# A change to a kernel

A Trainium2 kernel in Tile. Each change is traced through the code before it is run; then its result is given, and at the end why.

## The inputs

From the reference program:

~~~python
D_MODEL = 1024
BATCH = 1
SEQ = 256
DEPTH = 2
N_MEM = 256
HEAD_DIM = 64
ROPE_THETA = 500000.0
ROPE_FRACTION = 4
RMS_EPS = 1e-6
NEG_INF = -1e30
TINY = 1e-20
DSA_HEADS = 8
DSA_IDX_HEADS = 8
DSA_IDX_DIM = 32
DSA_TOPK = 256
DSA_QBLOCK = 128
MOBA_HEADS = 8
MOBA_BLOCK = 256
MOBA_TOPK = 3
MOBA_QBLOCK = 32
NSA_HEADS = 16
NSA_GROUPS = 4
NSA_CMP_LEN = 32
NSA_CMP_STRIDE = 16
NSA_SEL_LEN = 64
NSA_SEL_TOPK = 16
NSA_WINDOW = 512
NSA_QBLOCK = 32
NSA_FORCE = 1e4
MEM_HEADS = 4
MEM_HEAD_DIM = 128
D_FF = ((8 * D_MODEL + 3 * 256 - 1) // (3 * 256)) * 256
AB_SIZES = (DSA_HEADS * HEAD_DIM, HEAD_DIM, HEAD_DIM, DSA_IDX_HEADS * DSA_IDX_DIM, DSA_IDX_DIM, DSA_IDX_HEADS, MOBA_HEADS * HEAD_DIM, MOBA_HEADS * HEAD_DIM, MOBA_HEADS * HEAD_DIM)
AB_WIDTH = sum(AB_SIZES)
AB_MIX_WIDTH = (DSA_HEADS + MOBA_HEADS) * HEAD_DIM
C_SIZES = (NSA_HEADS * HEAD_DIM,) + (NSA_GROUPS * HEAD_DIM,) * 6 + (NSA_HEADS * 3,)
C_WIDTH = sum(C_SIZES)
C_MIX_WIDTH = NSA_HEADS * HEAD_DIM
def setup_inputs(seed=0):
    out = dict(first_inputs(seed))
    for name, value in second_inputs(seed + 1).items():
        if name != "x":
            out[name + "_2"] = value
    return out
def setup_inputs(seed=0):
    import zlib
    import numpy as np
    out = dict(_drawn_inputs(seed))
    spreads = {}
    factors = {'norm_mem': 8.0,
     'norm_mem_src': 8.0,
     'dsa_q_norm': 8.0,
     'dsa_k_norm': 8.0,
     'moba_q_norm': 8.0,
     'moba_k_norm': 6.549,
     'nsa_q_norm': 8.0,
     'nsa_kcmp_norm': 8.0,
     'nsa_ksel_norm': 8.0,
     'nsa_kwin_norm': 8.0,
     'nsa_cmp_pos_k': 8.0,
     'mem_q_norm': 8.0,
     'mem_k_norm': 8.0,
     'norm1_g_2': 3.481,
     'pool_scale_2': 8.0,
     'conv_b_2': 14.545,
     'rg_b_r_2': 44.74,
     'rg_b_i_2': 64.0,
     'norm2_g_2': 12.571,
     'router_group_b_2': 28.091,
     'router_expert_b_2': 44.747,
     'norm_f_g_2': 8.164}
    for name, (base, spread) in spreads.items():
        noise = np.random.default_rng([zlib.crc32(name.encode()), seed]).standard_normal(out[name].shape)
        drawn = base * np.exp(spread * noise) if base else spread * noise
        out[name] = jnp.asarray(drawn.astype(out[name].dtype))
    for name, factor in factors.items():
        out[name] = (out[name] * factor).astype(out[name].dtype)
    return out
~~~

## The kernel

This version passes the check below. Parts that the changes do not touch are left out, as marked.

~~~python
import numpy as np
from contextlib import ExitStack
import concourse.bass as bass
import concourse.tile as tile
from concourse import mybir
FT = mybir.dt.float32
FR = mybir.dt.float32r
BF = mybir.dt.bfloat16
I32 = mybir.dt.int32
AF = mybir.ActivationFunctionType
OP = mybir.AluOpType
AX = mybir.AxisListType
S = 256
# ... lines 14 to 20 left out
XW = 5 * S + 16
# ... lines 22 to 48 left out
class Kern:
# ... lines 50 to 52 left out
    RING = (("xt", "xtl"), ("raw1", "raw0"), ("raw1", "raw1")) + tuple(("raw2", f"raw{i}") for i in range(5)) + (
        ("late", "ya"),) + (("raw", "raw"),) * RAW + (("late", "T"), ("late", "r"), ("xt", "xth"), ("xt", "xth"), ("xt", "xtl"),
                                                      ("late", "ga"), ("cp", "x"))
    AHEAD = 2
    extra = {}
    after = None
# ... lines 59 to 119 left out
        return self.tc.issue_after(self.after[e]) if self.after and key[0] not in self.after[2] else NULL
# ... lines 121 to 228 left out
    def norm_tok(self, xf, outs=None):
        nc, V, gain = self.nc, self.nc.vector, self.gain
# ... lines 231 to 233 left out
        for t in range(2):
            if xf is self.xr and self.y:
                self.add_resid(t)
            o = outs[t] if outs else self.wk.tile([128, XW], FT, tag="xs", name="xs", bufs=3)
# ... lines 238 to 240 left out
            elif outs is xf:
                junk = self.wk.tile([128, D + 1], FT, tag="scr", name="scr", bufs=1)
# ... lines 243 to 255 left out
    def begin(self):
# ... lines 257 to 259 left out
        nc, V, gain = self.nc, self.nc.vector, self.gain
# ... lines 261 to 268 left out
        def prep(t):
            o = self.wk.tile([128, XW], FT, tag="xs", name="xs", bufs=3)
# ... lines 271 to 277 left out
        def stat(t):
            junk = self.wk.tile([128, D + 1], FT, tag="scr", name="scr", bufs=1)
# ... lines 280 to 342 left out
        self.after = (*self.evacs, ())
# ... lines 344 to 380 left out
    def head_norm(self, srcs, nh, dh, gain, dst, eps=(EPS, EPS)):
# ... lines 382 to 385 left out
        for t in range(len(srcs)):
            scr = self.wk.tile([128, 512], FT, tag="hsc", name="hsc", bufs=1)
# ... lines 388 to 394 left out
    def rope(self, dst, nh, dh, tab):
        nc = self.nc
        rot = dh // 4
        hf = rot // 2
        C, Sg = self.rt[tab]
        for t in range(2):
            dv = dst[t].rearrange("p (h d) -> p h d", h=nh)[:, :, :rot]
            t1 = self.wk.tile([128, 128], FT, tag="rp1", name="rp1", bufs=2)
            t2 = self.wk.tile([128, 128], FT, tag="rp2", name="rp2", bufs=2)
# ... lines 404 to 406 left out
            nc.vector.tensor_tensor(v2[:, :, :hf], dv[:, :, hf:], Sg[:, t, None, :hf].to_broadcast([128, nh, hf]), op=OP.mult)
            nc.vector.tensor_tensor(v2[:, :, hf:], dv[:, :, :hf], Sg[:, t, None, hf:].to_broadcast([128, nh, hf]), op=OP.mult)
# ... lines 409 to 429 left out
    def stack_q(self, src, nh, dst, ts=(0, 1), wait=0.0, scale=None):
        nc = self.nc
        def one(t, s_, h0, m):
            st = self.wk.tile([128, 8, 2, 64], FR, tag="stk", name="stq", bufs=2)[:, :m]
            sv = s_[:, h0 * 64:(h0 + m) * 64].rearrange("p (h d) -> p h d", h=m)
# ... lines 435 to 444 left out
                        nc.tensor.transpose(self.fr(b)[:, k * 128:(k + 1) * 128], st[:, q + k].rearrange("p r d -> p (r d)"), self.identr)
                    self.evac(dst(h0 + q)[:, :, t * 128:(t + 1) * 128], b.rearrange("p (k n) -> p k n", k=4))
            if wait:
                self.later(wait, T)
            else:
                T()
        for t, s_ in zip(ts, src):
            for h0 in range(0, nh, 8):
                one(t, s_, h0, min(8, nh - h0))
    def stack_k(self, src, nh, dst):
        nc = self.nc
        for t in range(2):
            for h0 in range(0, nh, 4):
                m = min(4, nh - h0)
                st = self.wk.tile([128, 4, 4, 64], FR, tag="stk", name="stk", bufs=2)[:, :m]
                sv = src[t][:, h0 * 64:(h0 + m) * 64].rearrange("p (h d) -> p h d", h=m)
                for r in range(2):
                    nc.scalar.activation(st[:, :, r, :], sv, AF.Copy)
                for r in range(2):
                    nc.vector.tensor_tensor(st[:, :, 2 + r, :], sv, st[:, :, 0, :], op=OP.subtract)
                for j in range(2):
                    b = self.bank("kT")
                    for k in range(m):
                        nc.tensor.transpose(self.fr(b)[:, k * 128:(k + 1) * 128],
                                            st[:, k, 2 * j:2 * j + 2].rearrange("p r d -> p (r d)"), self.identr)
                    self.evac(dst(j)[:, h0:h0 + m, t * 128:(t + 1) * 128], b[:, :m * 128].rearrange("p (k n) -> p k n", k=m))
    def consts(self):
        nc, a, cp, V = self.nc, self.a, self.cp, self.nc.vector
        self.x = cp.tile([128, 2, D + 1], FT, tag="x", name="x")
        self.xr = [self.x[:, t, :] for t in range(2)]
        nc.sync.dma_start(self.x[:, 0, :D], a["x"][0][0:128, :])
        self.load_gain()
        self.preload(1)
        nc.sync.dma_start(self.x[:, 1, :D], a["x"][0][128:256, :])
        self.preload(2)
        pi_ = cp.tile([128, 2], I32, name="pi_")
        nc.sync.dma_start(pi_, a["positions"].rearrange("b (t p) -> p (b t)", p=128))
        hp = self.hp = self.wk.tile([128, XW], FT, tag="xs", name="hp", bufs=3)[:, :1024]
        src = a["head_gains"]
        nc.sync.dma_start(hp, bass.AP(tensor=src.tensor, offset=src.offset, ap=[[0, 128], [1, 1024]]) if not self.dry else NULL)
        V.memset(self.x[:, :, D:], 0.032)
        self.mhalf = cp.tile([128, 16], FT, name="mhalf")
        V.memset(self.mhalf, -0.5)
        self.warm = cp.tile([128, 1], FT, name="warm")
        nc.scalar.activation(self.warm, self.mhalf[:, :1], AF.Copy)
        jp = self.jp = cp.tile([128, 128], I32, name="jp")
        nc.gpsimd.iota(jp, pattern=[[1, 128]], base=0, channel_multiplier=-1)
        self.ident = cp.tile([128, 128], FT, name="ident")
        V.tensor_scalar(self.ident, jp, 0.0, None, op0=OP.is_equal)
        self.pi_ = pi_
        self.xs0 = self.begin()
    def consts2(self):
        nc, a, cp, V, jp = self.nc, self.a, self.cp, self.nc.vector, self.jp
        self.identb = cp.tile([128, 128], BF, name="identb")
        V.tensor_scalar(self.identb, jp, 0.0, None, op0=OP.is_equal)
        self.identr = cp.tile([128, 128], FR, name="identr")
        V.tensor_copy(self.identr, self.ident)
        self.diag01 = cp.tile([128, 128], FT, name="diag01")
        V.tensor_scalar(self.diag01, jp, 0.0, None, op0=OP.is_le)
        self.caus1 = cp.tile([128, 256], FT, name="caus1")
        V.memset(self.caus1[:, :128], 0.0)
        self.diagf = self.caus1[:, 128:]
        V.tensor_scalar(self.diagf, jp, 0.0, NEG, op0=OP.is_gt, op1=OP.mult)
        self.diagb = cp.tile([128, 128], BF, name="diagb")
        V.tensor_copy(self.diagb, self.diagf)
        if not self.dry:
            self.prefetch(3)
        with self.tc.issue_after(self.last_lo):
            self.rope_base(self.pi_)
            self.tables("ab")
            self.tables("nsa")
            self.mgk = [self.mem_gain(i) for i in range(2)]
        self.rwt = cp.tile([128, KT, 21], FT, name="rwt")
        self.rb = cp.tile([128, 20], FT, name="rb")
        nc.sync.dma_start(self.rwt, a["router_w"])
        src = a["router_b"]
        nc.sync.dma_start(self.rb, bass.AP(tensor=src.tensor, offset=src.offset, ap=[[0, 128], [1, 20]]) if not self.dry else NULL)
    HG = ("dsa_q_norm", "dsa_k_norm", "moba_q_norm", "moba_k_norm", "nsa_q_norm", "nsa_kcmp_norm",
          "nsa_ksel_norm", "nsa_kwin_norm")
    def hgain(self, n):
# ... lines 525 to 531 stand in the diff
            Sg = cp.tile([128, 2, 2 * hf], FT, tag=f"rS{name}", name=f"rS{name}")
            gb = lambda c: g[:, None, c:c + hf].to_broadcast([128, 2, hf])
            c_, s_ = cs[:, :, o:o + hf], sn[:, :, o:o + hf]
            if g is None:
                V.tensor_copy(C[:, :, :hf], c_)
                V.tensor_copy(C[:, :, hf:], c_)
                V.tensor_scalar(Sg[:, :, :hf], s_, -1.0, None, op0=OP.mult)
                V.tensor_copy(Sg[:, :, hf:], s_)
            else:
                V.tensor_tensor(C[:, :, :hf], c_, gb(0), op=OP.mult)
                V.tensor_tensor(C[:, :, hf:], c_, gb(hf), op=OP.mult)
                V.scalar_tensor_tensor(Sg[:, :, :hf], s_, -1.0, gb(hf), op0=OP.mult, op1=OP.mult)
                V.tensor_tensor(Sg[:, :, hf:], s_, gb(0), op=OP.mult)
            self.rt[name] = (C, Sg)
        def kgain(name, q, k, keep=16):
            g = cp.tile([128, 64], FT, tag=f"g{name}", name=f"g{name}")
            V.scalar_tensor_tensor(g, self.hgain(k), 0.125, self.hgain(q), op0=OP.mult, op1=OP.mult)
            if keep:
                V.memset(g[:, :keep], 1.0)
                k8 = cp.tile([128, 16], FT, tag="k8", name=f"k8{name}")
                V.tensor_scalar(k8, self.hgain(k)[:, :16], 0.125, None, op0=OP.mult)
                tab(name, k8)
            self.kg[name] = g
        if which == "ab":
            self.rt, self.kg = {}, {}
            tab("idx", None, 8, 4)
            kgain("ka", "dsa_q_norm", "dsa_k_norm")
            tab("qa", self.hgain("dsa_q_norm"))
            kgain("kb", "moba_q_norm", "moba_k_norm")
            tab("qb", self.hgain("moba_q_norm"))
        elif which == "nsa":
            kgain("kc", "nsa_q_norm", "nsa_kcmp_norm", 0)
            kgain("ks", "nsa_q_norm", "nsa_ksel_norm")
            kgain("kw", "nsa_q_norm", "nsa_kwin_norm")
            tab("qn", self.hgain("nsa_q_norm"))
    GAINS = (("norm_mix", 0), ("norm_mem_src", 0), ("norm_mem", 0), ("norm_mem_src", 1), ("norm_ffn", 0), ("norm_mix", 1),
             ("norm_mem", 1), ("norm_ffn", 1), ("norm1_g_2", 0), ("norm_f_g_2", None))
    def load_gain(self):
        name, i = self.GAINS[self.n_gain]
        self.n_gain += 1
        src = self.a[name] if i is None else self.a[name][i]
        g = self.gain = self.gp.tile([128, D], FT, tag="gain", name="gain")
# ... lines 574 to 580 stand in the diff
        V.tensor_copy(pf, pi_)
        fr = cp.tile([128, NF], FT, name="fr")
        col = 0
        for half, rot in ((8, 16), (4, 8)):
            for i in range(half):
                nc.gpsimd.memset(fr[:, col:col + 1], float(np.float32(THETA ** (-(i * 2.0 / rot)))))
                col += 1
        ang, k, r = (self.wk.tile([128, 128], FT, tag=f"rp{i}", name="ra", bufs=2)[:, :2 * NF].rearrange("p (t n) -> p t n", t=2)
                     for i in (1, 2, 1))
        for t in range(2):
            V.tensor_scalar(ang[:, t, :], fr, pf[:, t:t + 1], None, op0=OP.mult)
        MAGIC = 12582912.0
        V.tensor_scalar(k, ang, float(1.0 / (2 * np.pi)), MAGIC, op0=OP.mult, op1=OP.add)
        V.tensor_scalar(k, k, MAGIC, None, op0=OP.subtract)
        c1 = 6.28125
        rem = 2 * np.pi - c1
        c2 = float((np.array(rem, np.float32).view(np.int32) & np.int32(-4096)).view(np.float32))
        c3 = float(np.float32(rem - c2))
        for c in (c1, c2, c3):
            V.scalar_tensor_tensor(r, k, -c, ang if c == c1 else r, op0=OP.mult, op1=OP.add)
        PI = 3.1415925
        V.tensor_scalar(r, r, PI, -PI, op0=OP.min, op1=OP.max)
        self.sn, self.cs = w("sn"), w("cs")
        V.tensor_scalar(k, r, -1.0, None, op0=OP.mult)
        V.tensor_tensor(k, k, r, op=OP.min)
        V.tensor_scalar(k, k, float(np.pi / 2), None, op0=OP.add)
        nc.scalar.activation(self.sn, r, AF.Sin)
        nc.scalar.activation(self.cs, k, AF.Sin)
    def pipe(self, units, f1=0.65, f2=0.65):
        n = len(units)
        for s in range(n + 3):
            if s < n:
                units[s].s()
            if 0 <= s - 1 < n:
                units[s - 1].a2()
            self.fill(f1)
            if 0 <= s - 2 < n:
                units[s - 2].b()
            self.fill(f2)
            if 0 <= s - 3 < n:
                units[s - 3].c()
    def out_filler(self, name, y, OTh, OTl):
        h = [[] for _ in range(4)]
        def gen(c, ts):
            return self.outp(y[0], lambda k: OTh[:, 2 * c + k, :], lambda k: OTl[:, 2 * c + k, :],
                             name, (0,), 256 * c, 2, c == 0, c == 3, ts, h[c])
        def add(c):
            self.fillers.append(gen(c, (0, 1) if c < 2 else (0,)))
            if c == 3:
                self.fillers += [gen(2, (1,)), gen(3, (1,))]
        return add
    def mixer_ab(self):
        nc, at = self.nc, self.at
        xs = self.xs0
        rss, hes = self.rss, self.hes
        done = self.done
        kvi = at.tile([128, 2, 424], FT, name="kvi")
        idxT = [at.tile([128, S], FT, tag="PT", name="idxT", bufs=4) for _ in range(3)]
        dup = at.tile([128, 2, 128], FT, tag="P", name="dup", bufs=3)
        kaT = at.tile([128, 2, 1, S], FR, name="kaT")
        def epi_idx(t, b):
            nc.scalar.activation(kvi[:, t, :], b[:, :424], AF.Copy, scale=rss[t])
            if t == 0:
                return
            ak = [kvi[:, t, 0:64] for t in range(2)]
            ix = [kvi[:, t, 128:416] for t in range(2)]
            self.rope(ix, 9, 32, "idx")
            for t in range(2):
                nc.vector.tensor_copy(dup[:, t, 0:128].rearrange("p (r w) -> p r w", r=4), self.rep(kvi[:, t, 384:416], 4, 32))
            self.head_norm(ak, 1, 64, self.kg["ka"], ak)
            self.rope(ak, 1, 64, "ka")
        def idx_T():
            for t in range(2):
                b = self.bank("iT")
                tr = nc.tensor.transpose
                tr(b[:, 0:128], kvi[:, t, 128:256], self.ident)
                tr(b[:, 128:256], kvi[:, t, 256:384], self.ident)
                tr(b[:, 256:384], dup[:, t, 0:128], self.ident)
                for j in range(3):
                    self.evac(idxT[j][:, t * 128:(t + 1) * 128], b[:, j * 128:(j + 1) * 128])
        xT = self.first_proj(xs, "h0", [("ab_w_in", (0,), 512, 424)], epi_idx)
        qaT = at.tile([128, 8, S], FR, name="qaT")
        qbT = at.tile([128, 8, S], FR, name="qbT")
        kbT = at.tile([128, 2, 8, S], FR, name="kbT")
        vb = at.tile([128, 2, 512], FT, name="vb")
        def qk_epi(name, gain, fn):
            def epi(banks):
                tmp = self.wk.tile([128, XW], FT, tag="xs", name="qktmp", bufs=3)[:, :D].rearrange("p (t n) -> p t n", t=2)
                d = [tmp[:, t, :] for t in range(2)]
                self.head_norm([b[:, :512] for b in banks], 8, 64, gain, d, hes)
                self.rope(d, 8, 64, name)
                def T():
                    fn(d)
                    done.add(name)
                self.later(6.0, T)
            return epi
        def v_epi(dst, name):
            def epi(banks):
                for t in range(2):
                    nc.scalar.activation(dst[:, t, :], banks[t][:, :512], AF.Copy, scale=rss[t])
                done.add(name)
            return epi
        F = self.fillers
        F.append(self.proj_x(xT, "ab_w_in", (0,), 0, 512, qk_epi("qa", None, lambda d: self.stack_q(d, 8, lambda h: qaT[:, h:h + 4]))))
        F.append(self.proj_x(xT, "ab_w_in", (0,), 936, 512, qk_epi("qb", None, lambda d: self.stack_q(d, 8, lambda h: qbT[:, h:h + 4]))))
        F.append(self.proj_x(xT, "ab_w_in", (0,), 1448, 512, qk_epi("kb", self.kg["kb"], lambda d: self.stack_k(d, 8, lambda j: kbT[:, j]))))
        F.append(self.proj_x(xT, "ab_w_in", (0,), 1960, 512, v_epi(vb, "vb")))
        self.fill(6.0)
        idx_T()
        self.mem_T(0)
        self.stack_k([kvi[:, t, 0:64] for t in range(2)], 1, lambda j: kaT[:, j])
# ... lines 692 to 694 left out
        for t in (1, 0):
            N = 256 if t else 128
            for h0 in range(4):
# ... lines 698 to 701 left out
                rl = self.wk.tile([128, D + 1], FT, tag="scr", name="rl", bufs=1)
# ... lines 703 to 804 left out
    def mixer_nsa(self):
# ... lines 806 to 829 left out
        cT = [self.wk.tile([128, XW], FR, tag="xs", name="cT", bufs=3) for _ in range(2)]
# ... lines 831 to 877 left out
        def k_norm_T(srcs, br, name, eps=(EPS, EPS)):
            d = [self.wk.tile([128, 256], FT, tag="kn", name="knt", bufs=4) for t in range(2)]
# ... lines 880 to 900 left out
        def q_epi(o):
            def epi(banks):
                tmp = self.wk.tile([128, XW], FT, tag="xs", name="nqt", bufs=3)[:, :D].rearrange("p (t n) -> p t n", t=2)
# ... lines 904 to 970 left out
        class Unit:
# ... lines 972 to 988 left out
                u.P = at.tile([128, 2, 256], FT, tag="P", name="P", bufs=3)
                nc.vector.tensor_reduce(u.nm, bv, axis=AX.X, op=OP.max, negate=True)
                for r in range(2):
                    nc.scalar.activation(u.P[:, r, :N], bv[:, r, :], AF.Exp, bias=u.nm[:, r:r + 1], accum_out=u.sm[:, r:r + 1])
            def a2(u):
                nc.vector.reciprocal(u.sm, u.sm)
                nc.vector.tensor_tensor(u.sm, u.sm, gts[:, u.t, 3 * u.h + 1:3 * u.h + 3], op=OP.mult)
                for r, eng in enumerate((nc.vector, nc.gpsimd)):
                    eng.tensor_scalar(u.P[:, r, :u.N], u.P[:, r, :u.N], u.sm[:, r:r + 1], None, op0=OP.mult)
            def b(u):
                if u.t == 0:
                    PTs[u.h] = K.wk.tile([128, XW], FT, tag="xs", name="PT", bufs=3)[:, :768].rearrange("p (r n) -> p r n", r=2)
                pt = PTs[u.h]
                b = K.bank("PT")
                nk = u.N // 128
                for r in range(2):
                    for k in range(nk):
                        c = r * u.N + k * 128
                        nc.tensor.transpose(b[:, c:c + 128], u.P[:, r, k * 128:(k + 1) * 128], K.ident)
                K.tick(0.22 * nk)
                bv = b[:, :2 * u.N].rearrange("p (r n) -> p r n", r=2)
                if u.t == 0:
                    nc.scalar.activation(pt[:, :, 0:128], bv, AF.Copy)
                else:
                    nc.scalar.activation(pt[:, 0, 128:384], bv[:, 0, :], AF.Copy)
                    nc.vector.tensor_copy(pt[:, 1, 128:384], bv[:, 1, :])
            def c(u):
                if not (u.e and u.t):
                    return
                K.need("v")
                K.need("vc")
                pt, pc = (PTs.pop(u.h - 1), PTs.pop(u.h)), PCs.pop(u.p)
                O = K.bank("O")
                gs = slice(u.g * 64, u.g * 64 + 64)
                es = [slice(0, 64), slice(64, 128)]
                for e in range(2):
                    K.mm(O[es[e], 0:256], vcS[:15, u.g, :], pc[:15, e, :], True, False)
                for k in range(2):
                    for r, v in enumerate((vs, vw)):
                        for e in range(2):
                            if k == 0:
                                K.mm(O[es[e], 0:256], v[:, 0, gs], pt[e][:, r, 0:256], False, False)
                            else:
                                K.mm(O[es[e], 128:256], v[:, 1, gs], pt[e][:, r, 256:384], False, r == 1)
                K.tick(2.0)
                nc.scalar.activation(OTh[:, u.p, :], O[:, :256], AF.Copy)
                nc.vector.tensor_tensor(OTl[:, u.p, :], O[:, :256], OTh[:, u.p, :], op=OP.subtract)
                if u.p % 2:
                    if not y:
                        y.append(K.new_y())
                    out_fill(u.p // 2)
        units = []
        for p in range(8):
            units.append(Cmp(p))
            for e in range(2):
                units += [Unit(2 * p + e, 0), Unit(2 * p + e, 1)]
        out_fill = self.out_filler("nsa_w_out", y, OTh, OTl)
        F.append(self.kv_late[1])
        self.pipe(units, 0.26, 0.26)
        self.fill_all()
        self.resid(y[0])
        self.run_after(self.kv_late[2])
    def need(self, name):
        while name not in self.done:
            if self.fillers:
                self.fill(0.5)
            elif self.defer:
                self.flush()
            else:
                raise RuntimeError(name)
    def rep(self, ap, n, w):
        return ap[:, None, :].to_broadcast([128, n, w])
    def mem_T(self, i):
        V = self.nc.vector
        ms = []
        for t in range(2):
            m = self.wk.tile([128, XW], FT, tag="xs", name="memx", bufs=3)
            self.nc.sync.dma_start(m[:, :D], self.a["mem"][0][t * 128:(t + 1) * 128, :])
            V.memset(m[:, D:D + 1], 0.032)
            ms.append(m)
# ... lines 1069 to 1075 stand in the diff
        nc, mp, V = self.nc, self.mp, self.nc.vector
        kmT = mp.tile([128, 4, S], FT, tag="kmT", name="kmT", bufs=1)
        vm = mp.tile([128, 2, 512], FT, tag="vm", name="vm", bufs=1)
        self.kv = (kmT, vm)
        gk = self.mgk[i]
        hi, lo = self.memT
        def piece(c):
            wh, wl = self.wget("mem_w_kv", (i,), 0, 8, 256 * c, 256)
            b = self.bank("kv")
            for t in range(2):
                ts_ = slice(t * 128, (t + 1) * 128)
                for k in range(8):
                    self.mm3(b[:, t * 256:(t + 1) * 256], hi[:, k, ts_], lo[:, k, ts_], wh[:, k, :], wl[:, k, :], k == 0, k == 7)
                    if k % 4 == 3:
                        yield 1.3
            bs = [b[:, t * 256:(t + 1) * 256] for t in range(2)]
            if c >= 2:
                nc.scalar.activation(vm[:, :, 256 * (c - 2):256 * (c - 1)], b.rearrange("p (t n) -> p t n", t=2), AF.Copy)
                self.done.add(f"mkv{i}{c}")
                return
            d = [self.wk.tile([128, 256], FT, tag="kn", name="mkt", bufs=4) for t in range(2)]
            self.head_norm(bs, 2, 128, gk, d)
            def T():
                b = self.bank("kmT")
                for h in range(2):
                    for t in range(2):
                        o = h * 256 + t * 128
                        nc.tensor.transpose(b[:, o:o + 128], d[t][:, h * 128:(h + 1) * 128], self.ident)
                self.evac(kmT[:, 2 * c:2 * c + 2, :], b.rearrange("p (h n) -> p h n", h=2))
                self.done.add(f"mkv{i}{c}")
            self.later(4.0, T)
        return [piece(c) for c in range(4)]
    def mem_attn(self, i):
        nc, at, K = self.nc, self.at, self
        xs = self.begin()
        hes = self.hes
        qT = at.tile([128, 4, S], FT, tag="qmT", name="qmT", bufs=1)
        def q_epi(t, b):
            d = at.tile([128, 512], FT, tag="mq", name="mq", bufs=2)
            self.head_norm([b], 4, 128, None, [d], hes[t:])
            def T():
                b = self.bank("tT")
                for k in range(4):
                    nc.tensor.transpose(b[:, k * 128:(k + 1) * 128], d[:, k * 128:(k + 1) * 128], self.ident)
                self.evac(qT[:, :, t * 128:(t + 1) * 128], b.rearrange("p (k n) -> p k n", k=4))
                self.done.add(f"mq{i}{t}")
            self.later(5.0, T)
        self.first_proj(xs, "hm", [("mem_w_q", (i,), 0, 512)], q_epi)
        if i == 0:
            with self.tc.issue_after(self.evacs[0]), self.tc.issue_after(self.evacs[1]):
                self.mem_T(1)
        for c in range(4):
            self.need(f"mkv{i}{c}")
        kmT, vm = self.kv
        y = []
        OTh = at.tile([128, 4, S], FR, tag="mOh", name="mOh", bufs=1)
        OTl = at.tile([128, 4, S], FR, tag="mOl", name="mOl", bufs=1)
        hold = [[], []]
        class Unit:
            def __init__(u, h, t):
                u.h, u.t = h, t
            def s(u):
                K.need(f"mq{i}{u.t}")
                b = K.bank("S")
                K.mm(b[:, :256], qT[:, u.h, u.t * 128:(u.t + 1) * 128], kmT[:, u.h, :], True, True)
                K.tick(0.45)
                u.nm = K.sm.tile([128, 2], FT, tag="nm", name="nm", bufs=4)
                u.sm = K.sm.tile([128, 2], FT, tag="se", name="se", bufs=4)
                u.P = at.tile([128, 256], FT, tag="mP", name="mP", bufs=4)
                nc.vector.tensor_reduce(u.nm[:, :1], b[:, :256], axis=AX.X, op=OP.max, negate=True)
                nc.scalar.activation(u.P, b[:, :256], AF.Exp, bias=u.nm[:, :1], accum_out=u.sm[:, :1])
            def a2(u):
                nc.vector.reciprocal(u.sm[:, :1], u.sm[:, :1])
                nc.vector.tensor_scalar(u.P, u.P, u.sm[:, :1], None, op0=OP.mult)
            def b(u):
                b = K.bank("PT")
                for k in range(2):
                    nc.tensor.transpose(b[:, k * 128:(k + 1) * 128], u.P[:, k * 128:(k + 1) * 128], K.ident)
                K.tick(0.22)
                u.PT = at.tile([128, 256], FT, tag="mPT", name="mPT", bufs=4)
                K.evac(u.PT, b[:, :256])
# ... lines 1157 to 1176 left out
    def ffn(self, li):
# ... lines 1178 to 1201 left out
        xh, xl = self.first_proj(xs, "hf", [("ffn_w_in", (li,), 0, 256), ("ffn_w_in", (li,), DFF, 256)], first)
# ... lines 1203 to 1254 left out
        self.extra, self.after = {}, None
        if li == 0:
            self.run_after(self.kv_late[0])
    def block2(self, close_pool, close):
        nc, late = self.nc, self.late
        at, wk = self.b2, self.b3
# ... lines 1261 to 1265 left out
        u = w4(wk.tile([128, D], FT, tag="xs", name="pu", bufs=2))
# ... lines 1267 to 1284 left out
        pw = wk.tile([128, 4, 128], FT, name="pw")
# ... lines 1286 to 1291 left out
        V = nc.vector
        V.tensor_scalar(s0, lam, -1.0, None, op0=OP.mult)
        V.tensor_tensor(s1, s0, lam, op=OP.min)
        nc.scalar.activation(s1, s1, AF.Exp)
        V.tensor_scalar(s2, s1, 2.0, None, op0=OP.add)
        V.reciprocal(s2, s2)
        V.tensor_tensor(s1, s1, s2, op=OP.mult)
        V.tensor_tensor(s2, s1, s1, op=OP.mult)
# ... lines 1300 to 1303 left out
        V.tensor_tensor(s3, s3, s1, op=OP.mult)
        V.tensor_scalar(s0, s0, 0.0, None, op0=OP.max)
        V.scalar_tensor_tensor(s0, s3, 2.0, s0, op0=OP.mult, op1=OP.add)
        V.tensor_scalar(s1, s0, 8.0, None, op0=OP.mult)
# ... lines 1308 to 1357 left out
        z = wk.tile([128, 4, S], FT, tag="pz", name="pz", bufs=1)
        def pool():
            A = w4(wk.tile([128, D], FT, tag="xs", name="pA", bufs=2))
            B = w4(wk.tile([128, D], FT, tag="scr", name="pB", bufs=1))
# ... lines 1362 to 1367 left out
            for g in range(4):
                s_ = (A, B)[g % 2][:, g, :]
                V.scalar_tensor_tensor(z[:, g, 16:], s_[:, 16:], 1.0 / (2 << g), u[:, g, 16:], op0=OP.mult, op1=OP.subtract)
                V.tensor_tensor(z[:, g, :16], s_[:, :16], ic[:, g, :], op=OP.mult)
# ... lines 1372 to 1417 left out
        V.tensor_tensor(flat(i_), flat(i_), flat(xc), op=OP.mult)
# ... lines 1419 to 1427 left out
        V.tensor_tensor(flat(T_), flat(T_), flat(i_), op=OP.mult)
# ... lines 1429 to 1435 left out
        V.tensor_tensor(flat(hs), flat(hs), flat(gate), op=OP.mult)
# ... lines 1437 to 1440 left out
        V.tensor_tensor(flat(yl), flat(hs), flat(yh), op=OP.subtract)
# ... lines 1442 to 1445 left out
        gb = late.tile([128, 8, S], FT, tag="ga", name="gb")
        for c in range(4):
            wst("w_in_2", 3584 + 256 * c, 8, act_evac(gb, AF.Sigmoid, c))
# ... lines 1449 to 1455 left out
        for c in range(4):
            def epi(q, b, c=c):
                o = slice(2 * c, 2 * c + 2)
                t = self.mo.tile([128, 512], FT, tag="hT", name="gt", bufs=2).rearrange("p (m n) -> p m n", m=2)
                V.tensor_tensor(t, gb[:, o, :], v2(b), op=OP.mult)
# ... lines 1461 to 1479 left out
    def moe(self):
        nc, mo, V = self.nc, self.mo, self.nc.vector
# ... lines 1482 to 1509 left out
        V.tensor_scalar(jt, self.jp, 0.0, None, op0=OP.is_ge)
# ... lines 1511 to 1550 left out
        V.tensor_reduce(gx, oh, axis=AX.X, op=OP.max)
        V.tensor_tensor(pen, oh, bc4(gx), op=OP.is_lt)
# ... lines 1553 to 1556 left out
        rp, ex, comb = tmp(24), tmp(16), sm("comb", 2, 16)
        A = mo.tile([128, 2, 16], BF, name="A")
# ... lines 1559 to 1561 left out
        for t in range(2):
            V.match_replace(out=rp[:, t, :], in_to_replace=r8[:, t, :], in_values=wkr[:, t, :], imm_value=SENT)
        V.tensor_scalar(A, rp[:, :, 0:16], SENT, None, op0=OP.is_equal)
# ... lines 1565 to 1631 left out
        for p in range(8):
# ... lines 1633 to 1635 left out
            gb, ub = self.bank("g"), self.bank("u")
# ... lines 1637 to 1639 left out
            def hidden(h, n):
                cs = slice(128 * h, 128 * h + 128 * n)
                nc.scalar.activation(hg[:, cs], gb[:, cs], AF.Silu)
# ... lines 1643 to 1654 left out
            W = (("exp_w_gate_2", gb), ("exp_w_up_2", ub))
# ... lines 1656 to 1713 left out
        nc, tc, V = self.nc, self.tc, self.nc.vector
# ... lines 1715 to 1766 left out
    def emit(self):
# ... lines 1768 to 1770 left out
        with ExitStack() as ctx:
            E = ctx.enter_context
            self.cp = E(P("cp", bufs=1))
# ... lines 1774 to 1783 left out
    def layers(self, P, E):
        self.xt = E(P("xt", bufs=2))
        self.split = E(P("split", bufs=self.NSPLIT))
        with P("wk", bufs=2) as self.wk, P("mp", bufs=1) as self.mp, P("tp", bufs=1) as self.tp:
# ... lines 1788 to 1832 left out
    I = {k: np.asarray(v) for k, v in inputs.items()}
# ... lines 1834 to 1863 left out
~~~

## The check

Each version is built for the chip and then run in the instruction-level simulator with its race detector on. The run must end, and the outputs must be finite and agree with the reference within bounds. A version can fail by a data race, a semaphore race, a deadlock, NaN or inf, wrong values, a read of memory that it has not written, or a refusal by the build. The simulator fills memory that was never written with NaN and refuses most reads of bytes that still belong to an earlier tile. Tile gives a tile its slot at its first write; tiles of one tag take their slots in the order in which the code first writes them, while other ready work may be reordered; a deadlock over slots is found when the kernel is built.

## Change 1, to the kernel above

~~~diff
--- before.py
+++ after.py
@@ -525,7 +525,7 @@
         i = self.HG.index(n)
         return self.hp[:, 64 * i:64 * i + 64]
     def tables(self, which):
-        V, cp = self.nc.vector, self.tp
+        V, cp = self.nc.gpsimd, self.tp
         cs, sn = self.cs, self.sn
         def tab(name, g, o=0, hf=8):
             C = cp.tile([128, 2, 2 * hf], FT, tag=f"rC{name}", name=f"rC{name}")
@@ -574,7 +574,7 @@
         q = self.nc.sync if self.n_gain == 1 else self.nc.scalar
         q.dma_start(g, bass.AP(tensor=src.tensor, offset=src.offset, ap=[[0, 128], [1, D]]) if not self.dry else NULL)
     def rope_base(self, pi_):
-        nc, cp, V = self.nc, self.cp, self.nc.vector
+        nc, cp, V = self.nc, self.cp, self.nc.gpsimd
         NF = 12
         w = lambda n: cp.tile([128, 2, NF], FT, name=n)
         pf = cp.tile([128, 2], FT, name="pf")
@@ -1069,7 +1069,7 @@
         self.memT = self.split_T(self.norm_tok(ms, ms), f"m{i}")
     def mem_gain(self, i):
         gk = self.tp.tile([128, 128], FT, name=f"mgk{i}")
-        self.nc.vector.scalar_tensor_tensor(gk, self.hp[:, 512 + 128 * i:640 + 128 * i], 128.0 ** -0.5,
+        self.nc.gpsimd.scalar_tensor_tensor(gk, self.hp[:, 512 + 128 * i:640 + 128 * i], 128.0 ** -0.5,
                                             self.hp[:, 768 + 128 * i:896 + 128 * i], op0=OP.mult, op1=OP.mult)
         return gk
     def mem_kv(self, i):
~~~

### Trace

1. The hunks, in order.
   - Hunk 1: `tables` takes `V = self.nc.gpsimd`. Every `V.` op in `tab` and `kgain` moves to GpSimd: `tensor_copy`, `tensor_scalar`, `tensor_tensor`, `scalar_tensor_tensor`, `memset`. Tiles touched: `rC*`, `rS*`, `g*`, `k8` in pool `tp` (bufs=1), with reads of `hp`, `cs`, `sn`.
   - Hunk 2: `rope_base` takes `V = self.nc.gpsimd`. It touches `pf`, `ang`, `k`, `r` (tags rp1, rp2, bufs 2), and reads `pi_` (int32), `fr`, `pf[:, t:t+1]`.
   - Hunk 3: `mem_gain` issues `scalar_tensor_tensor` on GpSimd, from `hp` into `mgk{i}`.

2. Memory legality. Does any moved op touch PSUM, which the Trainium skill's PSUM page says GpSimd cannot access? `hp` comes from `self.wk.tile([128, XW] ... tag="xs")` and is filled by DMA; `pi_`, `fr` and `pf` come from `cp`; `ang/k/r` from `wk`; `C`, `Sg`, `g`, `k8` from `tp`. DMA fills `hp` and `pi_`, so those are in SBUF, and `fr` already takes `nc.gpsimd.memset`. `sn` and `cs` are `cp` tiles. No PSUM operand appears.

3. Is each opcode available on GpSimd? `eng.tensor_scalar(...)` with `nc.gpsimd` and a pointer scalar `u.sm[:, r:r + 1]` stands in the passing `a2`, the same form as `V.tensor_scalar(ang[:, t, :], fr, pf[:, t:t + 1], None, op0=OP.mult)`. `memset` and `tensor_copy` are listed GpSimd operations, and `tensor_tensor` is timed there. For `scalar_tensor_tensor` on GpSimd the printed lines show no use, and the Trainium skill does not say whether it is refused. This stays an open risk, carried to the last step.

4. `scalar_tensor_tensor` operands: in `mem_gain`, `[128,128]` fp32 slices of `hp` and an immediate. In `rope_base`, `r = k*(-c) + (ang or r)`, in place on the second and third trip with identical patterns. In `tab`, `gb(hf)` broadcasts `[128,2,hf]` from `g[:, None, ...]` with a step of 0 over t; dim 0 keeps the 128 partitions. Each has at most three dims, and all tiles start at partition 0.

5. Rounding: does the range reduction with `MAGIC` survive? `V.tensor_scalar(k, ang, 1/(2π), MAGIC, mult, add)` followed by a separate subtract needs the add rounded to fp32. Output `k` is fp32, so the stored value is 12582912 + n, and subtracting gives an integer n. If the multiply were fused or not, n differs at most at a tie. The GpSimd page says the ordinary elementwise path computes in fp32. Positions up to about 510 give n ≤ 81; c1 = 6.28125 has few bits, so k*c1 is exact. The clamp to ±3.1415925 bounds the Sin input. `min(-r, r) + π/2` lies in about [-π/2, π/2].

6. Int conversion: `V.tensor_copy(pf, pi_)` casts int32 to fp32 on GpSimd. `jp` on VectorE shows int32 input converted implicitly; GpSimd's `tensor_copy` as a cast is not printed. Positions are small, so an fp32 conversion is exact. No line suggests a bit copy.

7. Order across Q7 cores: the GpSimd page warns that consecutive Pool instructions do not synchronise cores when one reads partitions another core wrote. Each moved op is per partition: every operand starts at partition 0 with 128 rows, so core k reads only its own 16 partitions. `pf` is read per partition too. Tile emits the semaphores for cross-engine edges: GpSimd writes `r`, ScalarE reads it in `nc.scalar.activation(self.sn, r, AF.Sin)`, then GpSimd reads `self.sn` in `tab`. `V.tensor_scalar(k, k, π/2...)` precedes the second Sin in the same tracked way.

8. Slots: could `issue_after(self.last_lo)` close a cycle? It adds a NoSync edge only on `last_lo`'s own engine. If that was VectorE, the moved instructions now lose the edge and may run earlier; if it was GpSimd, they gain one. `last_lo` is assigned in omitted lines. An edge to an already traced instruction points backwards. The `hp` slot of `xs` (bufs=3) is released after its last readers: `mem_gain` and the hgain reads, all emitted in `consts2`. `rp1` takes `ang` then `r` in two slots, and `rp2` takes `k`. Later `rope` tiles wait for those releases, none of which depends on a later tile. `k8` with one slot: `tab(name, k8)` finishes its reads on the same engine before the next `k8` write. No cycle is formed.

9. Written before read: `C` halves [0,hf) and [hf,2hf) are both written; `Sg` likewise. `g` is written whole, and then `memset(g[:, :16])` overwrites its head on the same engine in tracked order. No allocation changes.

10. The riskiest access is `scalar_tensor_tensor` on GpSimd, whose acceptance no printed line settles; operands in SBUF and fp32 close the rules that are stated. Ordering is closed by Tile's dependency tracking together with partition-local work. Values stay fp32. The forecast is a pass, with a build refusal as the remaining alternative.

Verdict before the run: it passes the check (chance of passing: 77 in 100).

### Result

The version was refused by the build.

~~~text
ValueError: I-165: Engine Pool is invalid for TensorScalarPtr instruction. Must be DVE. A scalar_tensor_tensor runs only on the Vector engine (DVE), and the compiler refuses the program. Use nc.vector.scalar_tensor_tensor
  line 1780, in emit: if not self.layers(P, E):
  line 1789, in layers: self.consts2()
  line 513, in consts2: self.rope_base(self.pi_)
  line 600, in rope_base: V.scalar_tensor_tensor(r, k, -c, ang if c == c1 else r, op0=OP.mult, op1=OP.add)
~~~

## Trying a fix

Step 3's open risk is the fault: I-165 refuses Pool for `TensorScalarPtr` at line 600, `rope_base`'s `scalar_tensor_tensor`. The same slip stands in `tab`, `kgain` and `mem_gain`. Splitting each into `tensor_scalar` and `tensor_tensor` keeps the work on GpSimd; `cs` can hold the range reduction's product.

~~~diff
--- before.py
+++ after.py
@@ -541,10 +541,12 @@
                 V.tensor_tensor(C[:, :, :hf], c_, gb(0), op=OP.mult)
                 V.tensor_tensor(C[:, :, hf:], c_, gb(hf), op=OP.mult)
-                V.scalar_tensor_tensor(Sg[:, :, :hf], s_, -1.0, gb(hf), op0=OP.mult, op1=OP.mult)
+                V.tensor_scalar(Sg[:, :, :hf], s_, -1.0, None, op0=OP.mult)
+                V.tensor_tensor(Sg[:, :, :hf], Sg[:, :, :hf], gb(hf), op=OP.mult)
                 V.tensor_tensor(Sg[:, :, hf:], s_, gb(0), op=OP.mult)
             self.rt[name] = (C, Sg)
         def kgain(name, q, k, keep=16):
             g = cp.tile([128, 64], FT, tag=f"g{name}", name=f"g{name}")
-            V.scalar_tensor_tensor(g, self.hgain(k), 0.125, self.hgain(q), op0=OP.mult, op1=OP.mult)
+            V.tensor_scalar(g, self.hgain(k), 0.125, None, op0=OP.mult)
+            V.tensor_tensor(g, g, self.hgain(q), op=OP.mult)
             if keep:
                 V.memset(g[:, :keep], 1.0)
@@ -597,9 +599,10 @@
         c2 = float((np.array(rem, np.float32).view(np.int32) & np.int32(-4096)).view(np.float32))
         c3 = float(np.float32(rem - c2))
+        self.sn, self.cs = w("sn"), w("cs")
         for c in (c1, c2, c3):
-            V.scalar_tensor_tensor(r, k, -c, ang if c == c1 else r, op0=OP.mult, op1=OP.add)
+            V.tensor_scalar(self.cs, k, -c, None, op0=OP.mult)
+            V.tensor_tensor(r, self.cs, ang if c == c1 else r, op=OP.add)
         PI = 3.1415925
         V.tensor_scalar(r, r, PI, -PI, op0=OP.min, op1=OP.max)
-        self.sn, self.cs = w("sn"), w("cs")
         V.tensor_scalar(k, r, -1.0, None, op0=OP.mult)
         V.tensor_tensor(k, k, r, op=OP.min)
@@ -1070,6 +1073,6 @@
     def mem_gain(self, i):
         gk = self.tp.tile([128, 128], FT, name=f"mgk{i}")
-        self.nc.gpsimd.scalar_tensor_tensor(gk, self.hp[:, 512 + 128 * i:640 + 128 * i], 128.0 ** -0.5,
-                                            self.hp[:, 768 + 128 * i:896 + 128 * i], op0=OP.mult, op1=OP.mult)
+        self.nc.gpsimd.tensor_scalar(gk, self.hp[:, 512 + 128 * i:640 + 128 * i], 128.0 ** -0.5, None, op0=OP.mult)
+        self.nc.gpsimd.tensor_tensor(gk, gk, self.hp[:, 768 + 128 * i:896 + 128 * i], op=OP.mult)
         return gk
     def mem_kv(self, i):
~~~

No printed `scalar_tensor_tensor` remains on GpSimd. Each pair multiplies before the second operation in fp32 and works on the same partitions. `cs` has the shape of `k`, needs no extra space, and is overwritten by its Sin only after the last product is read. The refused build may have hidden another refusal: `tensor_tensor` with `OP.min` on Pool, or the int32 cast, has no printed precedent. A pass is more likely. Chance of passing: 77 in 100.

The patched version was refused by the build.

~~~text
AssertionError: tensor_tensor on nc.gpsimd: min with in0 dt.float32, in1 dt.float32 and out dt.float32 has no Pool-engine datapath: with a floating-point out the Pool engine runs only pow, or add, subtract and mult on floating-point inputs (neuron-cc: NCC_IBIR766 "the Pool engine only supports pow/add/subtract/mult for float TensorTensor", or NCC_IXCG966 / NCC_IXCG083 when in0 is a 32- or 64-bit integer); use nc.vector.tensor_tensor
  line 1783, in emit: if not self.layers(P, E):
  line 1792, in layers: self.consts2()
  line 513, in consts2: self.rope_base(self.pi_)
  line 608, in rope_base: V.tensor_tensor(k, k, r, op=OP.min)
~~~

### A second try, on top of the first

The run shows that the first fault is gone: the build went past the split range reduction and the clamp, and stopped at line 608, on a second fault that the first refusal had hidden. `V.tensor_tensor(k, k, r, op=OP.min)` has `k` and `r` in float32, and the message allows Pool only pow, or add, subtract and mult, for a floating-point output. The change's `V = self.nc.gpsimd` in `rope_base` sent it there. The line before it sets `k` to -r, so the pair computes -|r|. A repair on GpSimd needs that value without a two-tensor minimum. `min(r, 0) * 2 - r` gives r for negative r and -r otherwise, exactly. The `tensor_tensor` calls otherwise left in `rope_base`, `tables` and `mem_gain` use mult or add.

~~~diff
--- before.py
+++ after.py
@@ -605,6 +605,6 @@
         PI = 3.1415925
         V.tensor_scalar(r, r, PI, -PI, op0=OP.min, op1=OP.max)
-        V.tensor_scalar(k, r, -1.0, None, op0=OP.mult)
-        V.tensor_tensor(k, k, r, op=OP.min)
+        V.tensor_scalar(k, r, 0.0, 2.0, op0=OP.min, op1=OP.mult)
+        V.tensor_tensor(k, k, r, op=OP.subtract)
         V.tensor_scalar(k, k, float(np.pi / 2), None, op0=OP.add)
         nc.scalar.activation(self.sn, r, AF.Sin)
~~~

Subtract on float32 inputs is among the operations the message allows. The clamp, a GpSimd `tensor_scalar` beginning with `OP.min`, stands before line 608 and was not refused. Doubling a value within 3.1415925 is exact, so the Sin input keeps its value. No tile or instruction is added, and `k` and `r` keep their order. What remains is a refusal later in `tables`, or a scheduling fault that the refused builds could not reach. Chance of passing: 83 in 100.

The patched version passed the check.

The run confirms that the build accepts the split forms and the minimum rewritten with subtract, and that the values stay within bounds; the patched version was not run on a chip. It cures both refusals and keeps all the moved work on GpSimd. It gives up one instruction for two in `tab`, `kgain`, `mem_gain` and the range reduction. No hunk was tested alone, and the printed lines show no further place to mend.

## Why change 1 failed

The builder checks each instruction against its engine, and two of its rules decide the case. A `scalar_tensor_tensor`, which joins a scalar operation and a second tensor, runs only on the Vector engine. On GpSimd, a two-tensor operation with floating-point output is further limited by its operator, and a minimum is not allowed. Before the change `V` and `mem_gain` named `nc.vector`, which takes both forms.

On a chip. The build refuses this version, so no program exists and nothing reaches a chip.

The trace in hindsight. Step 3 met the deciding question and left it open: "the printed lines show no use". Step 10 then let fp32 SBUF operands outweigh it and forecast a pass. Step 4 checked only the operands of the same instruction, which cannot show that an engine has it.

The printed code gave a hint: before the change it uses `scalar_tensor_tensor` only through the vector engine, while GpSimd is given `iota`, `memset` and `tensor_scalar`. That is a warning, not proof; the rule itself is the builder's.

Step 3 also passed `tensor_tensor` because it is timed on GpSimd, but the GPSIMD page times an add. Step 5 looked at the value range of `min(-r, r)` and not at whether that engine has the operator. The second run refused it, so the change held a second fault, which the first refusal hid. The patched version keeps the work on GpSimd with subtract, and takes the minimum against an immediate in `tensor_scalar`.

To carry over. When an alias such as `V` is rebound from the vector engine to GpSimd, list every instruction issued through it and check each kind, with its operator and dtype, for that engine; `scalar_tensor_tensor` is Vector-only, whatever its operands' memory and dtype, and a `tensor_tensor` with floating-point output runs on GpSimd only as pow, or as add, subtract or mult on floating-point inputs, so `min` is refused there.
